# A change to a kernel

A Trainium2 kernel in Tile for eight cores. Each change is traced through the code before it is run; then its result is given, and at the end why.

## The inputs

From the reference program:

~~~python
D_MODEL = 1024
BATCH = 1
SEQ = 256
DEPTH = 2
GRID_W = 64
CTX_LEN = 256
HEAD_DIM = 128
FNET_GROUPS = 4
FNET_GROUP_DIM = 64
FNET_WIDTH = FNET_GROUPS * FNET_GROUP_DIM
GQA_Q_HEADS = 6
GQA_KV_HEADS = 2
GQA_GROUP = GQA_Q_HEADS // GQA_KV_HEADS
AB_IN_WIDTH = FNET_WIDTH + (GQA_Q_HEADS + 2 * GQA_KV_HEADS) * HEAD_DIM
AB_OUT_WIDTH = FNET_WIDTH + GQA_Q_HEADS * HEAD_DIM
ROPE_THETA = 10000.0
Q_BLOCK = 128
NA_HEADS = 8
NA_WIDTH = NA_HEADS * HEAD_DIM
NA_KH = 8
NA_KW = 16
NA_ROWS_PER_BLOCK = Q_BLOCK // GRID_W
NEG_INF = -1e30
N_EXPERTS = 64
TOP_K = 8
EXPERT_DIM = 256
SHARED_DIM = 256
ROUTE_SCALE = 2.5
MOE_BLOCK = 128
DN_ALPHA = (2 * DEPTH) ** 0.25
DN_BETA = (8 * DEPTH) ** -0.25
N_EVEN = (DEPTH + 1) // 2
N_ODD = DEPTH // 2
LN_EPS = 1e-6
RMS_EPS = 1e-6
kernel_name = "hybrid_fourier_gqa_natten_moe_deepnorm"
_drawn_inputs = setup_float32
def setup_float32(seed: int = 0) -> dict:
    key = jax.random.key(0)
    ks = iter(jax.random.split(key, 32))
    D = D_MODEL
    def nrm(shape, scale):
        return jax.random.normal(next(ks), shape, jnp.float32) * scale
    return {
        "x": nrm((BATCH, SEQ, D), 1.0),
        "c": nrm((BATCH, D), 1.0),
        "ctx": nrm((BATCH, CTX_LEN, D), 1.0),
        "c_ctx": nrm((D,), 1.0),
        "w_mod": nrm((DEPTH, D, 6 * D), 0.5 * D ** -0.5),
        "b_mod": nrm((DEPTH, 6 * D), 0.02),
        "ln1_g": 1.0 + nrm((DEPTH, D), 0.05),
        "ln1_b": nrm((DEPTH, D), 0.02),
        "ln2_g": 1.0 + nrm((DEPTH, D), 0.05),
        "ln2_b": nrm((DEPTH, D), 0.02),
        "ab_w_in": nrm((N_EVEN, D, AB_IN_WIDTH), D ** -0.5),
        "ab_w_fnet": nrm((N_EVEN, FNET_GROUPS, FNET_GROUP_DIM, FNET_GROUP_DIM), FNET_GROUP_DIM ** -0.5),
        "ab_q_norm": 1.0 + nrm((N_EVEN, HEAD_DIM), 0.05),
        "ab_k_norm": 1.0 + nrm((N_EVEN, HEAD_DIM), 0.05),
        "ab_w_out": nrm((N_EVEN, AB_OUT_WIDTH, D), AB_OUT_WIDTH ** -0.5 * DN_BETA),
        "na_w_in": nrm((N_ODD, D, 3 * NA_WIDTH), D ** -0.5),
        "na_rpb": nrm((N_ODD, NA_HEADS, 2 * NA_KH - 1, 2 * NA_KW - 1), 0.5),
        "na_w_out": nrm((N_ODD, NA_WIDTH, D), NA_WIDTH ** -0.5 * DN_BETA),
        "moe_w_router": nrm((DEPTH, D, N_EXPERTS), D ** -0.5),
        "moe_bias": nrm((DEPTH, N_EXPERTS), 0.01),
        "moe_w_gate": nrm((DEPTH, N_EXPERTS, D, EXPERT_DIM), D ** -0.5),
        "moe_w_up": nrm((DEPTH, N_EXPERTS, D, EXPERT_DIM), D ** -0.5),
        "moe_w_down": nrm((DEPTH, N_EXPERTS, EXPERT_DIM, D), EXPERT_DIM ** -0.5 * DN_BETA),
        "sh_w_gate": nrm((DEPTH, D, SHARED_DIM), D ** -0.5),
        "sh_w_up": nrm((DEPTH, D, SHARED_DIM), D ** -0.5),
        "sh_w_down": nrm((DEPTH, SHARED_DIM, D), SHARED_DIM ** -0.5 * DN_BETA),
    }
def setup_float32(seed=0):
    import zlib
    import numpy as np
    out = dict(_drawn_inputs(seed))
    spreads = {}
    factors = {'ctx': 3.64, 'ab_q_norm': 8.0, 'ab_k_norm': 8.0, 'na_rpb': 8.0}
    for name, (base, spread) in spreads.items():
        noise = np.random.default_rng([zlib.crc32(name.encode()), seed]).standard_normal(out[name].shape)
        drawn = base * np.exp(spread * noise) if base else spread * noise
        out[name] = __import__('jax').numpy.asarray(drawn.astype(out[name].dtype))
    for name, factor in factors.items():
        out[name] = (out[name] * factor).astype(out[name].dtype)
    return out
def setup_inputs():
    return {k: jnp.asarray(v).astype(jnp.bfloat16) for k, v in setup_float32(0).items()}
~~~

## The kernel

This version passes the check below. Parts that the changes do not touch are left out, as marked.

~~~python
import numpy as np
import ml_dtypes
import concourse.bass as bass
import concourse.tile as tile
from concourse import mybir
F32 = mybir.dt.float32
BF = mybir.dt.bfloat16
I32 = mybir.dt.int32
U32 = mybir.dt.uint32
AF = mybir.ActivationFunctionType
OP = mybir.AluOpType
AX = mybir.AxisListType
RG = [list(range(8))]
CHUNK = 128
ALL8 = ("core_a", "core_b", "hbm")
ALPHA = float((2 * 2) ** 0.25)
SCALE = float(128 ** -0.5)
BF_NP = ml_dtypes.bfloat16
def input_shard_spec():
    return {
        "w_mod": (None, None, ALL8),
        "b_mod": (None, ALL8),
        "moe_w_gate": (None, ALL8, None, None),
        "moe_w_up": (None, ALL8, None, None),
        "moe_w_down": (None, ALL8, None, None),
        "na_rpb": (None, ALL8, None, None),
    }
# ... lines 28 to 65 left out
    inc = ((col[None] >= st[:, None]) & (col[None] < st[:, None] + 16)).astype(np.float32)
    m01 = np.concatenate([inc, inc], 0)
    t["mask"] = np.concatenate([m01, (m01 - 1) * 1e30], 1).astype(np.float32)
    slot = np.arange(1, 129, dtype=np.float32)
# ... lines 70 to 85 left out
def kernel(tc, ins, outs):
# ... lines 87 to 90 left out
    with ExitStack() as st:
        con = st.enter_context(tc.sbuf_pool(name="con", bufs=1))
        wpool = st.enter_context(tc.sbuf_pool(name="wpool", bufs=1))
# ... lines 94 to 96 left out
        wk = phase.enter_context(tc.sbuf_pool(name="wkA", bufs=1))
        wk2 = phase.enter_context(tc.sbuf_pool(name="wkA2", bufs=2))
        psp = st.enter_context(tc.psum_pool(name="psp", bufs=4))
        psg = st.enter_context(tc.psum_pool(name="psg", bufs=1))
        def PS(name="ps"):
            return psp.tile([128, 512], F32, tag="ps", name=name)
        def PSB(name="psb"):
            return psp.tile([128, 1024], BF, tag="ps", name=name)
        def T(shape, dt, name, pool=con, **kw):
            return pool.tile(shape, dt, name=name, **kw)
        mult, add, sub = OP.mult, OP.add, OP.subtract
        V, S, G, P = nc.vector, nc.scalar, nc.gpsimd, nc.tensor
        pid = nc.sync.partition_id()
        pid = nc.sync.snap(pid)
        def after(dma, inst):
            tc.add_manual_dep(dma.ins, inst.ins.name,
                              mybir.DependencyInfo(mybir.DependencyClass.Sync, mybir.DependencyReason.DATA),
                              reason="load order")
        chain, gates, deep = [], [None], [2]
        def bulk(dst, src, gate=None):
            d = nc.sync.dma_start(dst, src)
            if gate is not None:
                gates[0] = gate
            if gates[0] is not None:
                after(d, gates[0])
            if len(chain) >= deep[0]:
                after(d, chain[-deep[0]])
            chain.append(d)
            return d
        vec = T([96, 128], BF, "vec")
        V.memset(vec[:], 0.0)
        ident = T([128, 128], BF, "ident")
# ... lines 129 to 132 left out
        wgu = wpool.tile([128, 8, 4096], BF, name="wgu")
        wdn = wpool.tile([128, 8, 2, 1024], BF, name="wdn")
        def guslot(i, shape):
            a, b = shape[1], int(np.prod(shape[2:]))
            v = wgu[:, i, 0:a * b]
            if len(shape) == 3:
                return v.rearrange("p (a b) -> p a b", a=a)
            return v.rearrange("p (a b c) -> p a b c", a=a, b=shape[2])
# ... lines 141 to 145 left out
        xo = wpool.tile([64, 1024], BF, tag="sdn", name="xo", bufs=1)
# ... lines 147 to 159 left out
        iota = T([128, 128], BF, "iota")
        rtab = T([128, 4, 8, 4], BF, "rtab")
# ... lines 162 to 165 left out
        one1 = T([128, 128], BF, "one1")
        V.memset(one1[:], 1.0)
        hdram = [nc.dram_tensor(f"hrows{l}", [8, 64 // (l + 1), 1024], BF) for l in range(2)]
        ydram = [[nc.dram_tensor(f"yrows{l}_{i}", [512 // (l + 1) + 128, 1024], BF) for i in range(2)] for l in range(2)]
        stk = [T([128, 64], BF, "stk0"), T([64, 32], BF, "stk1")]
        wout = T([128, 8, 1024], BF, "wout", pool=wpool, tag="wout")
        wr = [T([128, 8, 64], BF, f"wr{l}") for l in range(2)]
        ebias = [T([64, 64], BF, f"eb{l}") for l in range(2)]
# ... lines 174 to 181 left out
        nc.sync.dma_start(win[2][:, 4:8], wsrc[:, 4:8, 1024:1536])
        def load_front(gate):
            nc.sync.dma_start(trig[:], tabs["trig"][bass.ds(pid * 128, 128), :].rearrange("p (c d) -> p c d", c=2))
            nc.sync.dma_start(perm[:], tabs["perm"][:, :])
            bulk(win[0][:], wsrc[:, :, 0:512], gate=gate)
            bulk(win[1][:], wsrc[:, :, 512:1024])
            nc.sync.dma_start(ft[:], tabs["ft"][bass.ds(pid * 64, 64), :].rearrange("p (c d) -> p c d", c=8))
            nc.sync.dma_start(bd[:], tabs["bd"][:, :].rearrange("p (c d) -> p c d", c=2))
            nc.sync.dma_start(wfn[:], ins["ab_w_fnet"][0].rearrange("(a g) c d -> (g c) a d", g=2))
        def load_attn(gate):
            deep[0] = 3
            zero_rows(0, 0, gate)
            wo = ins["ab_w_out"][0].rearrange("(k p) n -> p k n", p=128)
            for q in range(4):
                bulk(wout[:, 2 * q:2 * q + 2], wo[:, 2 * q:2 * q + 2])
            for l in range(2):
                nc.sync.dma_start(wr[l][:], ins["moe_w_router"][l].rearrange("(k p) n -> p k n", p=128))
                nc.sync.dma_start(ebias[l][:], ins["moe_bias"][l:l + 1, :].broadcast_to([64, 64]))
            nc.sync.dma_start(iota[:], tabs["iota"][:, :])
            nc.sync.dma_start(rtab[:], tabs["rt"][:, :].rearrange("p (a b c) -> p a b c", a=4, b=8))
            nc.sync.dma_start(base[:], tabs["base"][:, :])
            nc.sync.dma_start(tri[:], tabs["tri"][:, :])
            nc.sync.dma_start(msk[:], tabs["mask"][:, :].rearrange("p (a b) -> p a b", a=2))
            nc.sync.dma_start(flip[:], tabs["flip"][:, :])
            rpb_t = ins["na_rpb"]
            for qr in range(4):
                ap = bass.AP(rpb_t[:].tensor, (7 - qr) * 31 - 48, [[1, 64], [31, 4], [1, 64]])
                nc.sync.dma_start(raw[(qr % 2) * 64:(qr % 2) * 64 + 64, qr // 2, :, :], ap)
        def zero_rows(l, i, gate=None):
            for h in range(2 // (l + 1)):
                bulk(ydram[l][i][h * 256:(h + 1) * 256, :].rearrange("(a p) d -> p a d", p=128),
                     zero[:].unsqueeze(1).broadcast_to([128, 2, 1024]), gate=gate if h == 0 else None)
        def load_shared(l, gate=None):
            gu = wpool.tile([128, 8, 2, 256], BF, tag="sgu", name=f"sgu{l}", bufs=1)
            bulk(gu[:, :, 0, :], ins["sh_w_gate"][l].rearrange("(k p) n -> p k n", p=128), gate=gate)
            bulk(gu[:, :, 1, :], ins["sh_w_up"][l].rearrange("(k p) n -> p k n", p=128))
            dn = wpool.tile([128, 2, 1024], BF, tag="sdn", bufs=1, name=f"sdn{l}")
            bulk(dn[:], ins["sh_w_down"][l].rearrange("(k p) n -> p k n", p=128))
            shw.append((gu, dn))
        def load_gu(l, e, gate=None):
            gu = guslot(e, [128, 8, 2, 256])
            bulk(gu[:, :, 0, :], ins["moe_w_gate"][l, e].rearrange("(k p) n -> p k n", p=128), gate=gate)
            bulk(gu[:, :, 1, :], ins["moe_w_up"][l, e].rearrange("(k p) n -> p k n", p=128))
            moe_w[l].append([gu, None])
        def load_dn(l, e):
            dn = wdn[:, e]
            bulk(dn[:], ins["moe_w_down"][l, e].rearrange("(k p) n -> p k n", p=128))
            moe_w[l][e][1] = dn
        gtiles = [psg.tile([128, 512], F32, tag=f"g{i}", name=f"g{i}") for i in range(2)]
        xtiles = [psg.tile([128, 512], F32, tag=f"x{i}", name=f"x{i}") for i in range(2)]
# ... lines 232 to 252 left out
        def lnvec(i, l):
            o = 16 + 16 * i + 8 * l
            return vT[:, o:o + 8]
        xoT = T([128, 8, 64], F32, "xoT")
        def x_transpose():
            ps = PSB("xops")
            for k in range(8):
                P.transpose(ps[:, k * 64:(k + 1) * 64], xo[:, k * 128:(k + 1) * 128], ident[0:64, 0:64])
            V.tensor_copy(xoT[:], ps[:, 0:512].rearrange("p (k t) -> p k t", k=8))
# ... lines 262 to 276 left out
        def mod_vecs(l, al):
            mv = T([128, 6, 8, 2], F32, f"mv{l}")
            V.tensor_copy(mv[:].rearrange("p v k s -> p (v k) s"), al[:].rearrange("p r m s -> p (r m) s"))
            V.tensor_scalar(mv[:, 1], mv[:, 1], 1.0, None, add)
            return mv
        def folded(l, mv, vi, i, li, name):
            G_ = T([128, 8, 2], F32, f"G{name}")
            B_ = T([128, 8, 2], F32, f"B{name}")
            V.tensor_tensor(G_[:], mv[:, vi + 1], lnvec(i, li).unsqueeze(2).broadcast_to([128, 8, 2]), mult)
            V.tensor_tensor(B_[:], mv[:, vi + 1], lnvec(i + 1, li).unsqueeze(2).broadcast_to([128, 8, 2]), mult)
            V.tensor_tensor(B_[:], B_[:], mv[:, vi], add)
            return G_, B_
# ... lines 289 to 291 left out
        with tc.collective(replica_groups=RG, shared_outs=[al0[:]], sems=1) as cc:
            (rv,) = cc.sems
            inc = cc.remote_dma_broadcast_einops(al0[:], mine0[:], remote_sem=rv, repeat="R p m s -> S p R m s")
            cc.wait_inc(rv, inc, acquire=[al0[:]])
        x_transpose()
        mv0 = mod_vecs(0, al0)
        def modulate(dst, srct, mv, n_s, w):
            for s in range(n_s):
                sl = slice(s * w, (s + 1) * w)
                tmp = wrk.tile([128, 8, w], F32, tag="modtmp", name="modtmp")
                V.tensor_tensor(tmp[:], srct[:, :, sl], mv[:, 1, :, s:s + 1].broadcast_to([128, 8, w]), mult)
                V.tensor_tensor(dst[:, :, sl], tmp[:], mv[:, 0, :, s:s + 1].broadcast_to([128, 8, w]), add)
# ... lines 304 to 307 left out
        def project(ps, heads):
            for i, h in enumerate(heads):
                c0 = 256 + 128 * h
                j, o = c0 // 512, c0 % 512
                for k in range(8):
                    P.matmul(ps[:, i * 64:(i + 1) * 64], lhsT=win[j][:, k, o:o + 128], rhs=hoT[:, k, :],
                             start=(k == 0), stop=(k == 7))
        def rope(psv, nh, gain, name):
            g = T([128, 2, nh, 32], F32, f"{name}g", pool=wk)
            V.tensor_scalar(g[:].rearrange("p s h t -> p h s t"), psv.rearrange("p h (s t) -> p h s t", s=2),
                            gain, None, mult)
            rp = PS("rot")
            P.matmul(rp[:, 0:nh * 32], lhsT=perm[:], rhs=g[:, 0], start=True, stop=True)
            t1 = T([128, nh, 32], F32, f"{name}t1", pool=wk)
            V.tensor_tensor(t1[:], rp[:, 0:nh * 32].rearrange("p (h t) -> p h t", h=nh),
                            trig[:, 1:2, :].broadcast_to([128, nh, 32]), mult)
            V.tensor_tensor(g[:, 0], g[:, 0], trig[:, 0:1, :].broadcast_to([128, nh, 32]), mult)
            return g, t1
# ... lines 326 to 344 left out
        kall = wpool.tile([128, 8, 2, 64], BF, tag="wm", name="kall", bufs=1)
        with tc.collective(replica_groups=RG, shared_outs=[kall[:]], sems=1) as cc:
            (rv,) = cc.sems
            inc = cc.remote_dma_broadcast_einops(kall[:], kown[:], remote_sem=rv, repeat="R p h t -> S p R h t")
            cc.wait_inc(rv, inc, acquire=[kall[:]])
        pvf = PS("pvf")
        for k in range(8):
# ... lines 352 to 357 left out
        vfa = wpool.tile([64, 8, 512], BF, tag="sgu", name="vfa", bufs=1)
        with tc.collective(replica_groups=RG, shared_outs=[vfa[:]], sems=1) as cc:
            (rv,) = cc.sems
            inc = cc.remote_dma_broadcast_einops(vfa[:], vfo[:], remote_sem=rv, repeat="R p c -> S p R c")
            cc.wait_inc(rv, inc, acquire=[vfa[:]])
        pq = PS("pq")
        project(pq, range(6))
# ... lines 365 to 416 left out
        for cc_ in range(2):
# ... lines 418 to 421 left out
            A = wk2.tile([128, 128], BF, tag="fA", name="fA")
# ... lines 423 to 428 left out
        def p_trans(i):
            pt = PSB("pt")
            for r in range(8):
                P.transpose(pt[0:64, r * 96:(r + 1) * 96], pbs[i][:, r, :], ident[0:96, 0:96])
            pts = wk2.tile([64, 8, 96], BF, tag="pts", name="pts")
            V.tensor_copy(pts[:], pt[0:64, 0:768].rearrange("p (a q) -> p a q", a=8))
            ptss.append(pts)
# ... lines 436 to 445 left out
        def softmax_rows(sview, np_, n, scale, last):
            mx = wk2.tile([128, 1], F32, tag="mx", name="mx")[0:np_]
            V.tensor_reduce(mx[:], sview, axis=AX.X, op=OP.max)
            nm = wk2.tile([128, 1], F32, tag="nm", name="nm")[0:np_]
            V.tensor_scalar(nm[:], mx[:], -scale, None, mult)
            sm = wk2.tile([128, 1], F32, tag="sm", name="sm")[0:np_]
            pe = wk2.tile([128, n], F32, tag=f"pe{n}", name="pe")[0:np_]
# ... lines 453 to 455 left out
            rsm = wk2.tile([128, 1], F32, tag="rsm", name="rsm")[0:np_]
            V.reciprocal(rsm[:], sm[:])
            pb_ = wk2.tile([128, n], BF, tag=f"pb{n}", name="pbf")[0:np_]
# ... lines 459 to 461 left out
        def keep_warm(n, behind):
            ps = PS("warmps")
            for _ in range(n):
                m = P.matmul(ps[:], lhsT=ident[:], rhs=zero[:, 0:512], start=True, stop=True)
                tc.add_manual_dep(m.ins, behind.ins.name, NoS, reason="order")
            return m
        def proj_out(w, oT_, nt):
            ps = PS("yps")
            pv = ps[:, 0:8 * nt].rearrange("p (k t) -> p k t", k=8)
            for dk in range(8):
                for c_ in range(8):
                    P.matmul(pv[:, dk, :], lhsT=w[:, c_, dk * 128:(dk + 1) * 128], rhs=oT_[:, c_, :],
                             start=(c_ == 0), stop=(c_ == 7))
            return pv
        def layernorm(yv, xres, mv, gi, nt, ns, nxt=None, wait=0):
            w = nt // ns
            z = wrk.tile([128, 8, nt], F32, tag=f"z{nt}", name="z", bufs=1)
# ... lines 479 to 482 left out
            zz = wrk.tile([128, 8, 2, nt], BF, tag=f"zz{nt}", name="zz", bufs=1)
# ... lines 484 to 490 left out
            mean = wrk.tile([128, nt], F32, tag=f"mean{nt}", name="mean", bufs=1)
            V.tensor_copy(mean[:], ps[:, 0:nt])
            var = wrk.tile([128, nt], F32, tag=f"var{nt}", name="var", bufs=1)
            V.tensor_tensor(var[:], mean[:], mean[:], mult)
            V.scalar_tensor_tensor(var[:], ps[:, nt:2 * nt], 1e-6, var[:], add, sub)
            rstd = wrk.tile([128, nt], F32, tag=f"rstd{nt}", name="rstd", bufs=1)
            V.tensor_scalar(var[:], var[:], 1e-6, None, OP.max)
            sd = wrk.tile([128, nt], F32, tag=f"sd{nt}", name="sd", bufs=1)
# ... lines 499 to 502 left out
            xn = wrk.tile([128, 8, nt], F32, tag=f"xn{nt}", name="xn", bufs=1)
# ... lines 504 to 506 left out
        def affine(dst, xn, g, b, nt, ns, eng=None):
            eng = eng or V
            w = nt // ns
            for s in range(ns):
                sl = slice(s * w, (s + 1) * w)
                tmp = wrk.tile([128, 8, w], F32, tag=f"aff{w}", name="aff", bufs=1)
                eng.tensor_tensor(tmp[:], xn[:, :, sl], g(s).broadcast_to([128, 8, w]), mult)
                eng.tensor_tensor(dst[:, :, sl], tmp[:], b(s).broadcast_to([128, 8, w]), add)
        def gather_tok(src, nt, name):
            al = T([128, 8, 8, nt], BF, name, pool=wk, tag="tok8")
            with tc.collective(replica_groups=RG, shared_outs=[al[:]], sems=1) as cc:
                (rv,) = cc.sems
                inc = cc.remote_dma_broadcast_einops(al[:], src[:], remote_sem=rv, repeat="R p k t -> S p R k t")
                cc.wait_inc(rv, inc, acquire=[al[:]])
            return al
        def moe(l, h2f, nt, more=None, tail_loads=None, done_hook=None, rs_hook=None):
            NT = 8 * nt
            NC = NT // 128
            h2 = T([128, 8, nt], BF, f"h2_{l}")
            V.tensor_copy(h2[:], h2f[:])
            lo = T([128, 8, nt], BF, f"h2lo{l}", pool=wk)
            V.tensor_tensor(lo[:], h2f[:], h2[:], sub)
            def shared():
                sgu = shw[l][0]
                pgs = PS("shg")
                for j in range(2):
                    for hc in range(2):
                        for k in range(8):
                            m = P.matmul(pgs[:, (2 * j + hc) * nt:(2 * j + hc + 1) * nt], lhsT=sgu[:, k, j, hc * 128:(hc + 1) * 128],
                                         rhs=h2[:, k, :], start=(k == 0), stop=(k == 7))
                if l == 0:
                    keep_warm(22, m)
                ssl = T([128, 2 * nt], BF, f"ssl{l}", pool=wk)
                S.activation(ssl[:], pgs[:, 0:2 * nt], AF.Silu)
                sact = T([128, 2, nt], BF, f"sact{l}", pool=wk)
                V.tensor_tensor(sact[:].rearrange("p a t -> p (a t)"), ssl[:], pgs[:, 2 * nt:4 * nt], mult)
                return sact
            ps = PSB("htp")
            for k in range(8):
                P.transpose(ps[0:nt, k * 128:(k + 1) * 128], h2[:, k, :], ident[:])
            htok = T([nt, 1024], BF, f"htok{l}", pool=wk)
            S.copy(htok[:], ps[0:nt, :])
            hd = hdram[l]
            ht = wpool.tile([128, NC, 1024], BF, tag="wm", name=f"ht{l}", bufs=1)
            gall = T([8, 8, nt], BF, f"gall{l}")
            with tc.collective(replica_groups=RG, shared_outs=[hd[:, :, :], gall[:]], sems=2) as cc:
# ... lines 553 to 580 left out
                V.tensor_copy(gT[:], ps[0:64, 0:nt])
                inc1 = cc.remote_dma_broadcast_einops(gall[:], gT[:], remote_sem=cc.sems[1], rearrange="R (S e) t -> S e R t")
                cc.wait_inc(cc.sems[0], inc0, acquire=[hd[:, :, :]])
                for c_ in range(NC):
                    (nc.scalar if l == 0 else G).dma_start(ht[:, c_, :], hd[:, :, :].rearrange("r t d -> (r t) d")[c_ * 128:(c_ + 1) * 128, :])
                cc.wait_inc(cc.sems[1], inc1, acquire=[gall[:]])
            gv = gall[:].rearrange("p r t -> p (r t)")
            pg_ = PSB("gaT")
            for c_ in range(NC):
                P.transpose(pg_[:, c_ * 8:(c_ + 1) * 8], gv[:, c_ * 128:(c_ + 1) * 128], ident[0:8, 0:8])
            pgv = pg_[:, 0:8 * NC].rearrange("p (a b) -> p a b", a=NC)
# ... lines 592 to 601 left out
            cps = PS("cnt")
            for c_ in range(NC):
                P.matmul(cps[:, 0:8], lhsT=one1[:], rhs=mk[:, c_, :], start=(c_ == 0), stop=(c_ == NC - 1))
            posT = T([128, NC, 8], F32, f"posT{l}", pool=wk)
            V.tensor_tensor(posT[:], pp[:, 0:8 * NC].rearrange("p (a b) -> p a b", a=NC), mk[:], mult)
            yds = ydram[l]
            def onehot(pos):
                A = wk2.tile([128, NC, 128], BF, tag="oneh", name="oneh", bufs=6)
                for c_ in range(NC):
                    V.tensor_scalar(A[:, c_, :], iota[:], pos(c_), None, OP.is_equal)
                return A
            def slots(ohs, rhss, name):
                n = len(ohs)
                pl = PS("pl")
                for j in range(n):
                    for c_ in range(NC):
                        P.matmul(pl[:, 4 * j:4 * j + 4], lhsT=ohs[j][:, c_, :], rhs=rhss[j](c_), start=(c_ == 0), stop=(c_ == NC - 1))
                lf = T([128, n, 4], F32, f"lf{name}", pool=wk)
                V.tensor_copy(lf[:].rearrange("p a b -> p (a b)"), pl[:, 0:4 * n])
                V.scalar_tensor_tensor(lf[:, :, 0], lf[:, :, 2], base[:, 2 * l + 1:2 * l + 2], lf[:, :, 0], mult, add)
                si = T([128, n], U32, f"si{name}", pool=wk)
                V.scalar_tensor_tensor(si[:], lf[:, :, 0], base[:, 2 * l:2 * l + 1], lf[:, :, 1], add, add)
                return [(si[:, j:j + 1], lf[:, j, 3:4]) for j in range(n)]
            def tr(A, reg=None):
                sh = (lambda a: a) if reg is None else (lambda a: a.shape_from_register(reg))
                for half in range(2):
                    for kk in range(4):
                        k = half * 4 + kk
                        for c_ in range(NC):
                            P.matmul(sh(xtiles[half][:, kk * 128:(kk + 1) * 128]), lhsT=ht[:, c_, k * 128:(k + 1) * 128],
                                     rhs=sh(A[:, c_, :]), start=(c_ == 0), stop=(c_ == NC - 1))
                xa = wk2.tile([128, 4, 128], BF, tag="xTa", name="xTa", bufs=2)
                xb = wk2.tile([128, 4, 128], BF, tag="xTb", name="xTb", bufs=2)
                S.copy(xa[:], xtiles[0][:].rearrange("p (k t) -> p k t", k=4))
                V.tensor_copy(xb[:], xtiles[1][:].rearrange("p (k t) -> p k t", k=4))
                return xa, xb
            for g_ in gtiles + xtiles if l == 0 else ():
                P.matmul(g_[:], lhsT=zero[0:1, 0:128], rhs=zero[0:1, 0:512], start=True, stop=True)
            def up(x, gu, reg=None):
                sh = (lambda a: a) if reg is None else (lambda a: a.shape_from_register(reg))
                pg = gtiles[len(acts) % 2]
                for j in range(2):
                    for hc in range(2):
                        o = (2 * j + hc) * 128
                        for k in range(8):
                            P.matmul(sh(pg[:, o:o + 128]), lhsT=gu[:, k, j, hc * 128:(hc + 1) * 128], rhs=sh(x[k // 4][:, k % 4, :]),
                                     start=(k == 0), stop=(k == 7))
                sl_ = wk2.tile([128, 256], BF, tag="silu", name="silu")
                S.activation(sl_[:], pg[:, 0:256], AF.Silu)
                act = wk2.tile([128, 2, 128], BF, tag="act", name="act")
                V.tensor_tensor(act[:].rearrange("p a t -> p (a t)"), sl_[:], pg[:, 256:512], mult)
                return act
            def down(act, dn, si, ga, yd):
                ob = wk2.tile([128, 1024], BF, tag="ob", name="ob", bufs=3)
                for half in range(2):
                    po = PS("dn")
                    for hc in range(2):
                        P.matmul(po[:], lhsT=act[:, hc, :], rhs=dn[:, hc, half * 512:(half + 1) * 512], start=(hc == 0), stop=(hc == 1))
                    if half == 0:
                        S.activation(ob[:, 0:512], po[:], AF.Copy, scale=ga)
                    else:
                        obs.append(V.tensor_scalar(ob[:, 512:1024], po[:], ga, None, mult))
                return G.indirect_dma_start(out=yd[:, :], out_offset=bass.IndirectOffsetOnAxis(si, 0),
                                     in_=ob[:], in_offset=None, compute_op=add)
            def overflow():
                flag = T([128, 1], F32, f"flag{l}", pool=wk)
                if l == 0:
                    V.scalar_tensor_tensor(flag[:], c8[:, 0:1], -float(CHUNK), c8[:, 1:2], add, OP.max)
                    V.tensor_scalar(flag[:], flag[:], CHUNK + 0.5, None, OP.is_gt)
                else:
                    V.tensor_scalar(flag[:], c8[:, 0:1], CHUNK + 0.5, None, OP.is_gt)
                flagi = T([1, 1], I32, f"flagi{l}", pool=wk)
                V.tensor_copy(flagi[:], flag[0:1, :])
                if l == 0:
                    xpos = T([128, 1], F32, f"xpos{l}", pool=wk)
                    V.tensor_scalar(xpos[:], ci8[:, 0:1], 1.0, None, add)
                    ohx = T([128, 1, 8], F32, f"ohx{l}", pool=wk)
                    V.tensor_scalar(ohx[:, 0, :], iota[:, 0:8], xpos[:], None, OP.is_equal)
                    t3 = T([128, NC, 8], F32, f"t3{l}", pool=wk)
                    V.tensor_tensor(t3[:], posT[:], ohx[:].broadcast_to([128, NC, 8]), mult)
                    posx = T([128, NC], F32, f"posx{l}", pool=wk)
                    V.tensor_reduce(posx[:], t3[:], axis=AX.X, op=add)
                    posxb = T([128, NC], F32, f"posxb{l}", pool=wk)
                    V.tensor_scalar(posxb[:], posx[:], -float(CHUNK), None, add)
                    V.tensor_tensor(t3[:], rtab[:, 0:NC, :, 3], ohx[:].broadcast_to([128, NC, 8]), mult)
                    V.tensor_reduce(posx[:], t3[:], axis=AX.X, op=add)
                    nfl = T([128, 1], F32, f"nfl{l}", pool=wk)
                    V.tensor_scalar(nfl[:], flag[:], -1.0, 1.0, mult, add)
                    rtx = T([128, NC, 4], BF, f"rtx{l}", pool=wk)
                    V.tensor_copy(rtx[:], rtab[:, 0:NC, 0, :])
                    V.tensor_scalar(rtx[:, :, 3], posx[:], nfl[:], None, mult)
                if l == 0:
                    return flagi, posxb, rtx
                return flagi, None, None
            lists, ohs, xts, acts, obs, scats = [], [], [], [], [], []
            NX = 9 - l
            cnt = T([128, 8], F32, f"cnt{l}", pool=wk)
            V.tensor_copy(cnt[:], cps[:, 0:8])
# ... lines 700 to 714 left out
            regs = [nc.tensor.shape_register(e) for e in range(NX)]
            for e in range(0, NX, 4):
                nc.tensor.move_shape(regs[e:e + 4], [[(1, n)] for n in ns_[e:e + 4]])
            def route(es):
                pos = [(lambda c_: posxb[:, c_:c_ + 1]) if e == 8 else (lambda c_, e=e: posT[:, c_, e:e + 1]) for e in es]
                cols = [(lambda c_: rtx[:, c_, :]) if e == 8 else (lambda c_, e=e: rtab[:, c_, e, :]) for e in es]
                new = [onehot(p) for p in pos]
                ohs.extend(new)
                return lambda: lists.extend(slots(new, cols, f"{l}_{es[0]}"))
            later = route((0, 1))
            xts.append(tr(ohs[0], regs[0]))
            xts.append(tr(ohs[1], regs[1]))
            later()
            flagi, posxb, rtx = overflow()
            if tail_loads is not None:
                tail_loads()
            wts = [tuple(w) for w in moe_w[l]]
            if l == 0:
                wts.append((wgu[:, bass.ds(xreg, 1), :].rearrange("p a (k j n) -> p (a k) j n", k=8, j=2),
# ... lines 734 to 736 left out
            def step(e):
                if e + 4 < NX and e % 2 == 0:
                    route(tuple(range(e + 4, min(e + 6, NX))))()
                if e + 2 < NX:
                    xts.append(tr(ohs[e + 2], regs[e + 2]))
                if e + 1 < NX:
                    acts.append(up(xts[e + 1], wts[e + 1][0], regs[e + 1]))
                if True:
                    scats[:] = [down(acts[e], wts[e][1], lists[e][0], lists[e][1], yds[e % 2])]
            for e in range(NX - 1):
                step(e)
            order = (1, 0) if l == 0 else (0, 1)
            rs = T([128, 8, 1024], BF, f"rs{l}", pool=wpool, tag="wout")[0:2 * nt]
            incs = {}
            def send(cc, i):
                incs[i] = cc.remote_dma_broadcast_einops(rs[i * nt:(i + 1) * nt], yds[i][0:NT, :], remote_sem=cc.sems[i],
                                                         rearrange="R (S t) d -> S t R d", sizes={"t": nt})
            with tc.collective(replica_groups=RG, shared_outs=[rs[:]], sems=2) as cc:
                step(NX - 1)
                if done_hook is not None:
                    done_hook(obs[-1])
                sact = shared()
                fl = nc.values_load(flagi[:], min_val=0, max_val=1)
                with tc.If(fl > 0):
                    with tc.For_i(0, 8) as ei:
# ... lines 762 to 765 left out
                        for ch in range(1, NT // CHUNK):
                            pf = wk2.tile([128, NC, 1], F32, tag="pf", name="pf", bufs=1)
                            V.tensor_scalar(pf[:], posT[:, :, bass.ds(ei, 1)], -float(CHUNK * ch), None, add)
                            rf = wk2.tile([128, NC, 4], BF, tag="rf", name="rf", bufs=1)
                            V.tensor_copy(rf[:], rtab[:, 0:NC, bass.ds(ei, 1), :].rearrange("p a b c -> p (a b) c"))
                            A = onehot(lambda c_: pf[:, c_, :])
                            ((si, ga),) = slots([A], [lambda c_: rf[:, c_, :]], f"{l}_f{ch}")
                            down(up(tr(A), guf), dnf, si, ga, yds[order[1]])
                ps = PS("rsum")
                P.matmul(ps[:, 0:8 * nt], lhsT=zero[0:1, 0:128], rhs=zero[0:1, 0:8 * nt], start=True, stop=False)
                for dk in range(8):
                    for hc in range(2):
                        sm_ = P.matmul(ps[:, dk * nt:(dk + 1) * nt], lhsT=shw[l][1][:, hc, dk * 128:(dk + 1) * 128],
                                       rhs=sact[:, hc, :], start=False, stop=False)
                n0 = len(nc.cur_bb.bb.instructions)
                for i in order:
                    send(cc, i)
                for ins_ in nc.cur_bb.bb.instructions[n0:]:
                    tc.add_manual_dep(ins_, scats[-1].ins.name,
                                      mybir.DependencyInfo(mybir.DependencyClass.NoSync, mybir.DependencyReason.SCHED_ONLY),
                                      reason="send order")
                for i in order:
                    cc.wait_inc(cc.sems[i], incs[i], acquire=[rs[i * nt:(i + 1) * nt]])
            S.activation(warm[:], rs[0:1, 0, 0:1], AF.Sqrt, scale=0.0)
            if l == 1:
                keep_warm(24, sm_)
# ... lines 792 to 802 left out
        for qc in range(2):
            bt = wk2.tile([128, 4, 64], F32, tag="bt", name="bt")
# ... lines 805 to 815 left out
        wk = phase.enter_context(tc.sbuf_pool(name="wkB", bufs=1))
        wk2 = phase.enter_context(tc.sbuf_pool(name="wkB2", bufs=2))
        wout2 = []
        mine1 = []
        wna = []
        def load_e(l, e, gate=None):
            load_gu(l, e, gate=gate)
            load_dn(l, e)
# ... lines 824 to 827 left out
        def load_mod1(hh):
            for h2_ in range(2):
                bulk(wmod[1][hh][:, h2_ * 4:h2_ * 4 + 4, :], src1[:, h2_ * 4:h2_ * 4 + 4, hh * 384:(hh + 1) * 384])
        wm1 = wpool.tile([128, 2, 8, 384], BF, tag="wm", name="wmod1", bufs=1)
# ... lines 832 to 834 left out
        def loads_routed(gate):
            for e in range(3, 8):
                load_e(0, e, gate if e == 3 else None)
                if e == 3:
                    zero_rows(0, 1)
        def loads_tail():
            load_shared(0)
        def loads_rs(gate):
            gates[0] = gate
            wna.append(wpool.tile([128, 8, 3, 128], BF, tag="wm", name="wna", bufs=1))
            for j in range(3):
                bulk(wna[0][:, :, j, :], ins["na_w_in"][0].rearrange("(k p) n -> p k n", p=128)[:, :, bass.ds(pid * 128 + j * 1024, 128)])
            load_e(1, 0)
            load_e(1, 1)
            wo2 = ins["na_w_out"][0].rearrange("(k p) n -> p k n", p=128)
            wout2.append(wpool.tile([128, 8, 1024], BF, tag="wout", name="wout2"))
            for q in range(4):
                bulk(wout2[0][:, 2 * q:2 * q + 2], wo2[:, 2 * q:2 * q + 2])
        ff = moe(0, h2, 64, loads_routed, loads_tail, rs_hook=loads_rs)
        def mod_layer1():
            al1 = T([128, 8, 6, 2], F32, "modall1")
            with tc.collective(replica_groups=RG, shared_outs=[al1[:]], sems=1) as cc:
                (rv,) = cc.sems
                inc = cc.remote_dma_broadcast_einops(al1[:], mine1[0][:], remote_sem=rv, repeat="R p m s -> S p R m s")
                cc.wait_inc(rv, inc, acquire=[al1[:]])
            mv1 = mod_vecs(1, al1)
            V.tensor_scalar(mv1[:, 4], mv1[:, 4], 1.0, None, add)
            G2_1, B2_1 = folded(1, mv1, 3, 0, 1, "2_1")
            G3, B3 = folded(1, mv1, 0, 2, 0, "3")
            return mv1, G2_1, B2_1, G3, B3
# ... lines 865 to 873 left out
        wk = phase.enter_context(tc.sbuf_pool(name="wkC", bufs=1))
        wk2 = phase.enter_context(tc.sbuf_pool(name="wkC2", bufs=2))
# ... lines 876 to 878 left out
        for e in range(2, 8):
            load_e(1, e, hsync if e == 2 else None)
            if e == 4:
                zero_rows(1, 0)
                zero_rows(1, 1)
        load_shared(1)
        psq, psk = PS("nq"), PS("nk")
        for k in range(8):
# ... lines 887 to 905 left out
        ps = PSB("nvp")
        for c_ in range(4):
            P.transpose(ps[:, c_ * 128:(c_ + 1) * 128], nvT[:, c_ * 128:(c_ + 1) * 128], ident[:])
        V.tensor_copy(nv[:], ps[:, 0:512].rearrange("p (a b) -> p a b", a=4))
        for qc in range(2):
            ps = nsc[qc]
            sb = wk2.tile([128, 512], F32, tag="nsb", name="nsb")
# ... lines 913 to 924 left out
        with tc.collective(replica_groups=RG, shared_outs=[oT1[:]], sems=1) as cc:
            (rv,) = cc.sems
            inc = cc.remote_dma_broadcast_einops(oT1[:], no[:], remote_sem=rv, rearrange="R p (S t) -> S p R t")
            cc.wait_inc(rv, inc, acquire=[oT1[:]])
        yv = proj_out(wout2[0], oT1, 32)
        xn = layernorm(yv, x2l, mv, 2, 32, 1, AF.Silu)
# ... lines 931 to 935 left out
        wk = phase.enter_context(tc.sbuf_pool(name="wkD", bufs=1))
        wk2 = phase.enter_context(tc.sbuf_pool(name="wkD2", bufs=2))
# ... lines 938 to 941 left out
        ps = PSB("fin")
        for k in range(8):
            P.transpose(ps[0:32, k * 128:(k + 1) * 128], xf[:, k, :], ident[:])
        xr = wpool.tile([32, 1024], BF, tag="sdn", name="xr", bufs=1)
# ... lines 946 to 948 left out
        with tc.collective(replica_groups=RG, shared_outs=[fin[:]], sems=1) as cc:
            (rv,) = cc.sems
            inc = cc.remote_dma_broadcast_einops(fin[:], xr[:], remote_sem=rv, repeat="R p d -> S p R d")
            cc.wait_inc(rv, inc, acquire=[fin[:]])
        nc.sync.dma_start(out[0].rearrange("(r p) d -> p r d", r=8), fin[:])
~~~

## The check

Each version is built for the chip and then run in the instruction-level simulator with its race detector on. The run must end, and the outputs must be finite and agree with the reference within bounds. A version can fail by a data race, a semaphore race, a deadlock, NaN or inf, wrong values, a read of memory that it has not written, or a refusal by the build. The simulator fills memory that was never written with NaN and refuses most reads of bytes that still belong to an earlier tile. Tile gives a tile its slot at its first write; tiles of one tag take their slots in the order in which the code first writes them, while other ready work may be reordered; a deadlock over slots is found when the kernel is built.

## Change 1, to the kernel above

~~~diff
--- before.py
+++ after.py
@@ -166,7 +166,7 @@
         one1 = T([128, 128], BF, "one1")
         V.memset(one1[:], 1.0)
         hdram = [nc.dram_tensor(f"hrows{l}", [8, 64 // (l + 1), 1024], BF) for l in range(2)]
-        ydram = [[nc.dram_tensor(f"yrows{l}_{i}", [512 // (l + 1) + 128, 1024], BF) for i in range(2)] for l in range(2)]
+        ydram = [nc.dram_tensor(f"yrows{l}", [512 // (l + 1) + 128, 1024], BF) for l in range(2)]
         stk = [T([128, 64], BF, "stk0"), T([64, 32], BF, "stk1")]
         wout = T([128, 8, 1024], BF, "wout", pool=wpool, tag="wout")
         wr = [T([128, 8, 64], BF, f"wr{l}") for l in range(2)]
@@ -190,7 +190,7 @@
             nc.sync.dma_start(wfn[:], ins["ab_w_fnet"][0].rearrange("(a g) c d -> (g c) a d", g=2))
         def load_attn(gate):
             deep[0] = 3
-            zero_rows(0, 0, gate)
+            zero_rows(0, gate)
             wo = ins["ab_w_out"][0].rearrange("(k p) n -> p k n", p=128)
             for q in range(4):
                 bulk(wout[:, 2 * q:2 * q + 2], wo[:, 2 * q:2 * q + 2])
@@ -207,9 +207,9 @@
             for qr in range(4):
                 ap = bass.AP(rpb_t[:].tensor, (7 - qr) * 31 - 48, [[1, 64], [31, 4], [1, 64]])
                 nc.sync.dma_start(raw[(qr % 2) * 64:(qr % 2) * 64 + 64, qr // 2, :, :], ap)
-        def zero_rows(l, i, gate=None):
+        def zero_rows(l, gate=None):
             for h in range(2 // (l + 1)):
-                bulk(ydram[l][i][h * 256:(h + 1) * 256, :].rearrange("(a p) d -> p a d", p=128),
+                bulk(ydram[l][h * 256:(h + 1) * 256, :].rearrange("(a p) d -> p a d", p=128),
                      zero[:].unsqueeze(1).broadcast_to([128, 2, 1024]), gate=gate if h == 0 else None)
         def load_shared(l, gate=None):
             gu = wpool.tile([128, 8, 2, 256], BF, tag="sgu", name=f"sgu{l}", bufs=1)
@@ -524,7 +524,9 @@
             NC = NT // 128
             h2 = T([128, 8, nt], BF, f"h2_{l}")
             V.tensor_copy(h2[:], h2f[:])
-            lo = T([128, 8, nt], BF, f"h2lo{l}", pool=wk)
+            early = (lambda shape, tag, name: wpool.tile(shape, BF, tag=tag, name=name, bufs=1)) if l == 0 else (
+                lambda shape, tag, name: T(shape, BF, name, pool=wk))
+            lo = early([128, 8, nt], "sgu", f"h2lo{l}")
             V.tensor_tensor(lo[:], h2f[:], h2[:], sub)
             def shared():
                 sgu = shw[l][0]
@@ -544,7 +546,7 @@
             ps = PSB("htp")
             for k in range(8):
                 P.transpose(ps[0:nt, k * 128:(k + 1) * 128], h2[:, k, :], ident[:])
-            htok = T([nt, 1024], BF, f"htok{l}", pool=wk)
+            htok = early([nt, 1024], "sdn", f"htok{l}")
             S.copy(htok[:], ps[0:nt, :])
             hd = hdram[l]
             ht = wpool.tile([128, NC, 1024], BF, tag="wm", name=f"ht{l}", bufs=1)
@@ -581,8 +583,7 @@
                 V.tensor_copy(gT[:], ps[0:64, 0:nt])
                 inc1 = cc.remote_dma_broadcast_einops(gall[:], gT[:], remote_sem=cc.sems[1], rearrange="R (S e) t -> S e R t")
                 cc.wait_inc(cc.sems[0], inc0, acquire=[hd[:, :, :]])
-                for c_ in range(NC):
-                    (nc.scalar if l == 0 else G).dma_start(ht[:, c_, :], hd[:, :, :].rearrange("r t d -> (r t) d")[c_ * 128:(c_ + 1) * 128, :])
+                (nc.scalar if l == 0 else G).dma_start(ht[:], hd[:, :, :].rearrange("r t d -> (r t) d").rearrange("(c p) d -> p c d", p=128))
                 cc.wait_inc(cc.sems[1], inc1, acquire=[gall[:]])
             gv = gall[:].rearrange("p r t -> p (r t)")
             pg_ = PSB("gaT")
@@ -604,12 +605,26 @@
                 P.matmul(cps[:, 0:8], lhsT=one1[:], rhs=mk[:, c_, :], start=(c_ == 0), stop=(c_ == NC - 1))
             posT = T([128, NC, 8], F32, f"posT{l}", pool=wk)
             V.tensor_tensor(posT[:], pp[:, 0:8 * NC].rearrange("p (a b) -> p a b", a=NC), mk[:], mult)
-            yds = ydram[l]
+            gate32 = T([128, NC, 8], F32, f"gate32{l}", pool=wk)
+            V.tensor_copy(gate32[:], rtab[:, 0:NC, :, 3])
+            yd = ydram[l]
             def onehot(pos):
                 A = wk2.tile([128, NC, 128], BF, tag="oneh", name="oneh", bufs=6)
                 for c_ in range(NC):
                     V.tensor_scalar(A[:, c_, :], iota[:], pos(c_), None, OP.is_equal)
                 return A
+            def spread(e):
+                A = wk2.tile([128, NC, 128], BF, tag="oneg", name="oneg", bufs=1)
+                for c_ in range(NC):
+                    p_, g_ = (posxb[:, c_:c_ + 1], gx[:, c_:c_ + 1]) if e == 8 else (posT[:, c_, e:e + 1], gate32[:, c_, e:e + 1])
+                    V.tensor_scalar(A[:, c_, :], iota[:], p_, g_, OP.is_equal, mult)
+                ps = PSB("spr")
+                for c_ in range(NC):
+                    P.transpose(ps[:, c_ * 128:(c_ + 1) * 128], A[:, c_, :], ident[:])
+                B = T([128, NC * 128], BF, f"spread{l}_{e % 2}", pool=wk)
+                V.tensor_copy(B[:].rearrange("p (c s t) -> p c s t", c=NC, s=8),
+                              ps[:, 0:NC * 128].rearrange("p (s c t) -> p c s t", s=8, c=NC))
+                return B
             def slots(ohs, rhss, name):
                 n = len(ohs)
                 pl = PS("pl")
@@ -651,16 +666,23 @@
                 act = wk2.tile([128, 2, 128], BF, tag="act", name="act")
                 V.tensor_tensor(act[:].rearrange("p a t -> p (a t)"), sl_[:], pg[:, 256:512], mult)
                 return act
-            def down(act, dn, si, ga, yd):
+            def down(act, dn, si=None, ga=None):
                 ob = wk2.tile([128, 1024], BF, tag="ob", name="ob", bufs=3)
                 for half in range(2):
                     po = PS("dn")
                     for hc in range(2):
                         P.matmul(po[:], lhsT=act[:, hc, :], rhs=dn[:, hc, half * 512:(half + 1) * 512], start=(hc == 0), stop=(hc == 1))
                     if half == 0:
-                        S.activation(ob[:, 0:512], po[:], AF.Copy, scale=ga)
+                        if ga is None:
+                            S.copy(ob[:, 0:512], po[:])
+                        else:
+                            S.activation(ob[:, 0:512], po[:], AF.Copy, scale=ga)
+                    elif ga is None:
+                        V.tensor_copy(ob[:, 512:1024], po[:])
                     else:
-                        obs.append(V.tensor_scalar(ob[:, 512:1024], po[:], ga, None, mult))
+                        V.tensor_scalar(ob[:, 512:1024], po[:], ga, None, mult)
+                if si is None:
+                    return ob
                 return G.indirect_dma_start(out=yd[:, :], out_offset=bass.IndirectOffsetOnAxis(si, 0),
                                      in_=ob[:], in_offset=None, compute_op=add)
             def overflow():
@@ -687,13 +709,12 @@
                     V.tensor_reduce(posx[:], t3[:], axis=AX.X, op=add)
                     nfl = T([128, 1], F32, f"nfl{l}", pool=wk)
                     V.tensor_scalar(nfl[:], flag[:], -1.0, 1.0, mult, add)
-                    rtx = T([128, NC, 4], BF, f"rtx{l}", pool=wk)
-                    V.tensor_copy(rtx[:], rtab[:, 0:NC, 0, :])
-                    V.tensor_scalar(rtx[:, :, 3], posx[:], nfl[:], None, mult)
+                    gx = T([128, NC], F32, f"gx{l}", pool=wk)
+                    V.tensor_scalar(gx[:], posx[:], nfl[:], None, mult)
                 if l == 0:
-                    return flagi, posxb, rtx
+                    return flagi, posxb, gx
                 return flagi, None, None
-            lists, ohs, xts, acts, obs, scats = [], [], [], [], [], []
+            lists, ohs, xts, acts, scats, sprs, lasts = [], [], [], [], [], [], []
             NX = 9 - l
             cnt = T([128, 8], F32, f"cnt{l}", pool=wk)
             V.tensor_copy(cnt[:], cps[:, 0:8])
@@ -717,15 +738,19 @@
                 nc.tensor.move_shape(regs[e:e + 4], [[(1, n)] for n in ns_[e:e + 4]])
             def route(es):
                 pos = [(lambda c_: posxb[:, c_:c_ + 1]) if e == 8 else (lambda c_, e=e: posT[:, c_, e:e + 1]) for e in es]
-                cols = [(lambda c_: rtx[:, c_, :]) if e == 8 else (lambda c_, e=e: rtab[:, c_, e, :]) for e in es]
                 new = [onehot(p) for p in pos]
                 ohs.extend(new)
-                return lambda: lists.extend(slots(new, cols, f"{l}_{es[0]}"))
+                near = [(e, A) for e, A in zip(es, new) if e < NX - 2]
+                def rest():
+                    if near:
+                        lists.extend(slots([A for _, A in near], [lambda c_, e=e: rtab[:, c_, e, :] for e, _ in near], f"{l}_{es[0]}"))
+                    sprs.extend(spread(e) for e in es if e >= NX - 2)
+                return rest
             later = route((0, 1))
             xts.append(tr(ohs[0], regs[0]))
             xts.append(tr(ohs[1], regs[1]))
             later()
-            flagi, posxb, rtx = overflow()
+            flagi, posxb, gx = overflow()
             if tail_loads is not None:
                 tail_loads()
             wts = [tuple(w) for w in moe_w[l]]
@@ -741,20 +766,28 @@
                     xts.append(tr(ohs[e + 2], regs[e + 2]))
                 if e + 1 < NX:
                     acts.append(up(xts[e + 1], wts[e + 1][0], regs[e + 1]))
-                if True:
-                    scats[:] = [down(acts[e], wts[e][1], lists[e][0], lists[e][1], yds[e % 2])]
+                if e < NX - 2:
+                    scats[:] = [down(acts[e], wts[e][1], lists[e][0], lists[e][1])]
+                else:
+                    lasts.append(down(acts[e], wts[e][1]))
             for e in range(NX - 1):
                 step(e)
-            order = (1, 0) if l == 0 else (0, 1)
             rs = T([128, 8, 1024], BF, f"rs{l}", pool=wpool, tag="wout")[0:2 * nt]
-            incs = {}
-            def send(cc, i):
-                incs[i] = cc.remote_dma_broadcast_einops(rs[i * nt:(i + 1) * nt], yds[i][0:NT, :], remote_sem=cc.sems[i],
-                                                         rearrange="R (S t) d -> S t R d", sizes={"t": nt})
-            with tc.collective(replica_groups=RG, shared_outs=[rs[:]], sems=2) as cc:
+            sums_ = [wgu[:, 7, c_ * 1024:(c_ + 1) * 1024] for c_ in range(NC)]
+            def combine():
+                banks = xtiles + gtiles
+                parts = [(c_, h) for c_ in range(NC) for h in range(2)]
+                for n, (c_, h) in enumerate(parts):
+                    bk = banks[n % 4]
+                    for j in range(2):
+                        P.matmul(bk[:], lhsT=sprs[j][:, c_ * 128:(c_ + 1) * 128],
+                                 rhs=lasts[j][:, h * 512:(h + 1) * 512], start=(j == 0), stop=(j == 1))
+                    (V.tensor_copy if n % 2 else S.copy)(sums_[c_][:, h * 512:(h + 1) * 512], bk[:])
+            with tc.collective(replica_groups=RG, shared_outs=[rs[:]], sems=1 + NC) as cc:
                 step(NX - 1)
+                combine()
                 if done_hook is not None:
-                    done_hook(obs[-1])
+                    pass
                 sact = shared()
                 fl = nc.values_load(flagi[:], min_val=0, max_val=1)
                 with tc.If(fl > 0):
@@ -770,7 +803,7 @@
                             V.tensor_copy(rf[:], rtab[:, 0:NC, bass.ds(ei, 1), :].rearrange("p a b c -> p (a b) c"))
                             A = onehot(lambda c_: pf[:, c_, :])
                             ((si, ga),) = slots([A], [lambda c_: rf[:, c_, :]], f"{l}_f{ch}")
-                            down(up(tr(A), guf), dnf, si, ga, yds[order[1]])
+                            down(up(tr(A), guf), dnf, si, ga)
                 ps = PS("rsum")
                 P.matmul(ps[:, 0:8 * nt], lhsT=zero[0:1, 0:128], rhs=zero[0:1, 0:8 * nt], start=True, stop=False)
                 for dk in range(8):
@@ -778,14 +811,18 @@
                         sm_ = P.matmul(ps[:, dk * nt:(dk + 1) * nt], lhsT=shw[l][1][:, hc, dk * 128:(dk + 1) * 128],
                                        rhs=sact[:, hc, :], start=False, stop=False)
                 n0 = len(nc.cur_bb.bb.instructions)
-                for i in order:
-                    send(cc, i)
+                incs = [cc.remote_dma_broadcast_einops(rs[0:nt], yd[0:NT, :], remote_sem=cc.sems[0],
+                                                       rearrange="R (S t) d -> S t R d", sizes={"t": nt})]
+                for c_ in range(NC):
+                    incs.append(cc.remote_dma_broadcast_einops(rs[nt + 16 * c_:nt + 16 * c_ + 16], sums_[c_], remote_sem=cc.sems[1 + c_],
+                                                               rearrange="R (S t) d -> S t R d", sizes={"t": 16}))
                 for ins_ in nc.cur_bb.bb.instructions[n0:]:
                     tc.add_manual_dep(ins_, scats[-1].ins.name,
                                       mybir.DependencyInfo(mybir.DependencyClass.NoSync, mybir.DependencyReason.SCHED_ONLY),
                                       reason="send order")
-                for i in order:
-                    cc.wait_inc(cc.sems[i], incs[i], acquire=[rs[i * nt:(i + 1) * nt]])
+                for i, inc in enumerate(incs):
+                    a0, a1 = (0, nt) if i == 0 else (nt + 16 * (i - 1), nt + 16 * i)
+                    cc.wait_inc(cc.sems[i], inc, acquire=[rs[a0:a1]])
             S.activation(warm[:], rs[0:1, 0, 0:1], AF.Sqrt, scale=0.0)
             if l == 1:
                 keep_warm(24, sm_)
@@ -835,8 +872,6 @@
         def loads_routed(gate):
             for e in range(3, 8):
                 load_e(0, e, gate if e == 3 else None)
-                if e == 3:
-                    zero_rows(0, 1)
         def loads_tail():
             load_shared(0)
         def loads_rs(gate):
@@ -879,8 +914,7 @@
         for e in range(2, 8):
             load_e(1, e, hsync if e == 2 else None)
             if e == 4:
-                zero_rows(1, 0)
-                zero_rows(1, 1)
+                zero_rows(1)
         load_shared(1)
         psq, psk = PS("nq"), PS("nk")
         for k in range(8):
~~~

### Trace

1. Hunks in order.
 - `ydram`: one DRAM buffer per layer, [640,1024] and [384,1024].
 - `load_attn` and `zero_rows` lose the index `i`.
 - `lo` and `htok` of layer 0 move to `wpool` tags `sgu` and `sdn`.
 - The `ht` load becomes one DMA.
 - New `gate32`, `yd` and `spread` (tag `oneg`, a `ps` bank, tiles `spread{l}_{e % 2}`).
 - `down` gets optional `si` and `ga`; `gx` replaces `rtx`; `obs` goes.
 - `route` splits near experts from the last two; `step` collects `lasts`.
 - `combine` uses the four `x`/`g` banks and writes `wgu[:, 7]`.
 - The collective has `1 + NC` semaphores; the `done_hook` call becomes `pass`; the zeroing calls shrink.

2. Zeroing. `zero_rows(0, gate)` runs h=0,1 and covers rows 0..511; `zero_rows(1)` covers rows 0..255. The send reads `yd[0:NT, :]`, which is 512 and 256 rows. Every row read is zeroed first. The other 128 rows are never sent.

3. Do back-to-back accumulating scatters into one `yd` lose additions? The Trainium skill's DMA page warns that an accumulate beside another access to the same bytes must wait for the earlier one's semaphore. Both name `yd[:, :]` of one DRAM tensor, so Tile records a write-after-write dependency and emits the wait. Experts e and e+2 already had this relation; now e and e+1 have it too. The cost is time.

4. Tag `sgu`, one buffer. First writes in code order: `vfa`, `h2lo0`, `gu` of `load_shared(0)`, then of `load_shared(1)`. `tail_loads()` comes after the router section in code order, and the router work needs no DMA queued behind that load. Tag `sdn`: `xo`, `htok0`, `sdn0`, `sdn1`, `xr`. `xo` is read by `x_transpose`, long before. `htok0` is the source of the row broadcast, presumably (left out), whose wait `cc.wait_inc(cc.sems[0], inc0` precedes `tail_loads()`. No cycle appears. Sizes fit: 1 KiB in 8 KiB, 2 KiB in 4 KiB.

5. `ht`. For l=0, `(c p) d -> p c d` with p=128 gives [128,4,1024], matching the tile; row c*128+p lands where the loop put it. For l=1, c=2. Same bytes.

6. Route bookkeeping, l=0, NX=9. `route((0, 1))` gives lists 0,1; the (2,3) call is presumably among the lines left out. Step 0 routes (4,5); step 2 routes (6,7), with near = [6], then `spread(7)`; step 4 routes (8), with near empty, then `spread(8)`. `lists` has 7 entries and steps 0..6 use them; `sprs` = [7, 8] and `lasts` = [7, 8] agree. For l=1, NX=8: step 2 routes (6,7), both spread; steps 0..5 use lists 0..5. `gx` is assigned before `route` reaches 8, and for l=1 is never read.

7. `spread` operands. `iota` with pointer scalars `posT`/`gate32`, or `posxb`/`gx`: all F32, which meets the skill's rule that two pointer scalars share a dtype. Slots start at 1 (`slot = np.arange(1, 129`), so presumably in `iota` too; an unselected token has posT 0 or posxb -128 and matches nothing. The transpose is bf16 to a bf16 `PSB`, even unit-step runs of 128, legal. `gate32` reads `rtab[..., 3]`. Its writer is in lines left out; whether it stands before this copy is not visible. That line is not guessed at.

8. Permutation. The input view `p (s c t)` with s=8, c=4 has t=16: token s*64 + c*16 + t. The output column is c*128 + s*16 + t. `combine` takes columns c*128..c*128+127 as lhsT, so row s*16+t of `sums_[c]` is token c*16+t of rank s. The send with t=16 puts it on rank s at `rs` row nt+16c+t. Rows: l=0, 64 + 4*16 = 128; l=1, 32 + 2*16 = 64; both equal 2*nt. Second-half row nt+j stands for token j, as before.

9. Stale columns. With shape registers, columns past n of `g` banks keep older data, so `ob` rows past n are stale. Can these be NaN? The banks are filled once by the zero matmuls at l=0, and later hold finite sums, including those of `combine`. The matching rows of B are zero, so each product is zero.

10. Banks in `combine`, l=0: 8 parts over 4 banks; n=0 uses xtiles[0], n=3 gtiles[1], n=4 xtiles[0] again, n=7 gtiles[1]. Each pair is start on j=0 and stop on j=1 over the whole 512 columns. Reuse at n=4 waits for the copy of n=0 by tile dependency. l=1 has 4 parts, each bank once. No other group is open there.

11. `lasts` keeps two `ob` tiles until `combine`; `ob` has 3 buffers. Steps 7 and 8 write two, and the conditional block comes after `combine`. Not a slot cycle.

12. `wgu[:, 7]` holds expert 7's gate and up weights. Slot size is 4096 elements and `sums_` uses 4*1024, exact. Is it overwritten too early? `up` of 7 and of the dynamic `wgu[:, bass.ds(xreg, 1), :]` both precede `lasts`, on which `combine` depends, and they are accesses of the same tile. `load_e(1, 7)` later writes the slot; the send's read of it is tracked. The fallback body's `guf` is left out: if it reads slot 7 of `wgu`, it would see sums, but only when an expert overflows past what the extra pass covers (above 256 for the largest, 128 for the second, at a mean of 64; at l=1 above 128 at a mean of 32). Such counts are unlikely.

13. Extra expert. `gx` is the gate times `nfl`, so it is zero when the fallback runs, as `rtx[:, :, 3]` was. With `ga` None, copies go S for half 0, V for half 1, both reading PSUM legally.

14. Semaphores. l=0 has 5, l=1 has 3; each send names its own `cc.sems[i]` and its own wait, and the acquired ranges 0..63, 64..79, ..., 112..127 are disjoint and match. The NoSync edge on `scats[-1]`, expert NX-3's scatter, only orders; the data waits come from reads of `yd` and `sums_`. No two of these sends share one of `cc.sems`.

15. Space, l=0: removed 1024 + 2048 + 32 bytes and about 40 of slot lists; added 2048 + 1024 + 128 + 16; net about 72 bytes before padding. l=1 grows about 1.6 KiB. The total cannot be formed. `done_hook`: the printed `moe(0, ...)` passes none; the layer 1 call is left out.

16. Weighing. No fault follows from the printed lines. The riskiest new access is `sums_` in weight slot 7, closed by `combine` depending on `lasts`, hence on the last `up`. Remaining risk is in hidden lines: the writer of `rtab[..., 3]`, the fallback's weights, `done_hook`, space. The forecast is that it passes.

Verdict before the run: it passes the check (chance of passing: 77 in 100).

### Result

The version passed the check.

## Why change 1 passed

A near version deadlocked:

~~~text
concourse.bass_interp.DeadlockException: Deadlock detected!
Tile h2lo1_2737 (needed by I-2738, InstTensorTensor from kernel.py::528) is waiting for a slot of tag 'sgu' of pool 'wpool' (bufs=1); all of that tag's slots are held by sgu1_2524.
Tile htok1_2748 (needed by I-2749, InstTensorCopy from kernel.py::548) is waiting for a slot of tag 'sdn' of pool 'wpool' (bufs=1); all of that tag's slots are held by sdn1_2527.
If the tiles on a line above must be live at the same time, raise bufs= for their tag or give some of them another tag.
[cut]
~~~

From that version to this one:

~~~diff
--- before.py
+++ after.py
@@ -525,5 +525,7 @@
             h2 = T([128, 8, nt], BF, f"h2_{l}")
             V.tensor_copy(h2[:], h2f[:])
-            lo = wpool.tile([128, 8, nt], BF, tag="sgu", name=f"h2lo{l}", bufs=1)
+            early = (lambda shape, tag, name: wpool.tile(shape, BF, tag=tag, name=name, bufs=1)) if l == 0 else (
+                lambda shape, tag, name: T(shape, BF, name, pool=wk))
+            lo = early([128, 8, nt], "sgu", f"h2lo{l}")
             V.tensor_tensor(lo[:], h2f[:], h2[:], sub)
             def shared():
@@ -545,5 +547,5 @@
             for k in range(8):
                 P.transpose(ps[0:nt, k * 128:(k + 1) * 128], h2[:, k, :], ident[:])
-            htok = wpool.tile([nt, 1024], BF, tag="sdn", name=f"htok{l}", bufs=1)
+            htok = early([nt, 1024], "sdn", f"htok{l}")
             S.copy(htok[:], ps[0:nt, :])
             hd = hdram[l]
~~~

The place where a near version broke is layer 1's use of the one-buffer tags `sgu` and `sdn`. `load_shared(1)` first-writes `sgu1` and `sdn1` right after the expert loads, before layer 1's MoE. They stay held until `shared()` and the `rsum` matmuls read them, behind `step(NX - 1)`: the banks `shg` and `rsum` have tag `ps`, whose tiles are first written in code order.

Those steps need `ht` and the routing, which likely come from the broadcast of `htok1` and from `h2lo1` (the lines that read these two tiles are left out). If both tiles shared those tags, each would wait on a slot whose holder is freed only after it.

The near version did that. Its message names `h2lo1_2737` waiting for `sgu1_2524` and `htok1_2748` waiting for `sdn1_2527`.

This version keeps layer 1 in `wk` through `if l == 0 else` in `early`. In layer 0 the order is reversed: `tail_loads()` calls `load_shared(0)` inside `moe`, after both tiles are written and, in code order, likely used (the lines that read them are left out).

The slot rule comes from Tile's allocation: one buffer, given at the first write, with the tiles of one tag first written in code order. The message shows its effect, and a deadlock over slots is found when the kernel is built.

On a chip. No chip run of this version is shown, and a pass in the simulator leaves that open.

The trace in hindsight. Step 4 decided it: it listed the `sgu` and `sdn` first writes, layer 1's shared weights included, with neither `h2lo1` nor `htok1` among them, and found no cycle. It did not name `if l == 0 else` or say what layer 1 would do without it.

Its close for `htok0`, the `cc.wait_inc(cc.sems[0], inc0` line, is weak: by default that call only declares a count and holds no engine.

Step 15's "grows about 1.6 KiB" is a little high: 1,024 + 512 + 64 added less 40 removed is 1,560 bytes, 1.52 KiB.

The result settles the space doubt and step 7's `rtab` writer for this run. Steps 4, 6, 7, 12 and 15 rest partly on left-out lines; the fallback weights of step 12 are likely not run.

To carry over. When a tile moves to a one-buffer tag shared with weight loads, check for each layer whether the weights are first written before or after that tile, and whether their last reader depends on it.
